# A change to a kernel

A Trainium2 kernel in raw Bass. Each change is traced through the code before it is run; then its result is given, and at the end why.

## The inputs

From the reference program:

~~~python
D_MODEL = 2048
BATCH = 1
SEQ = 256
DEPTH = 2
HEAD_DIM = 128
DN_HEADS = 6
DN_CONV = 4
DN_CHUNK = 64
POOL_WINDOWS = (2, 4, 8, 16)
POOL_GROUPS = 4
POOL_GROUP_DIM = 128
SWA_HEADS = 6
SWA_KV_HEADS = 2
SWA_WINDOW = 128
SWA_BLOCK = 128
ROPE_THETA = 10000.0
D_FF = 5632
FFN_CONV = 3
NORM_EPS = 1e-6
DN_W = DN_HEADS * HEAD_DIM
POOL_W = POOL_GROUPS * POOL_GROUP_DIM
SWA_W = SWA_HEADS * HEAD_DIM
SWA_KV_W = SWA_KV_HEADS * HEAD_DIM
MIX_W = DN_W + POOL_W + SWA_W
IN_SIZES = (3 * DN_W, DN_W, DN_HEADS, DN_HEADS, POOL_W, SWA_W, SWA_KV_W, SWA_KV_W)
IN_W = int(sum(IN_SIZES))
IN_OFFSETS = tuple(int(v) for v in np.cumsum(IN_SIZES)[:-1])
kernel_name = "hybrid_parallel_heads_deltanet_pool_swa"
_drawn_inputs = setup_inputs
def setup_inputs(seed: int = 0) -> dict:
    key = jax.random.key(seed)
    ks = jax.random.split(key, 24)
    f32 = jnp.float32
    def nrm(k, shape, scale):
        return jax.random.normal(k, shape, f32) * scale
    def gain(k, shape):
        return 1.0 + 0.02 * jax.random.normal(k, shape, f32)
    x = jax.random.normal(ks[0], (BATCH, SEQ, D_MODEL), f32)
    offs = jax.random.randint(ks[1], (BATCH, 1), 0, 1024)
    positions = (offs + jnp.arange(SEQ)[None, :]).astype(jnp.int32)
    dt = jnp.exp(jax.random.uniform(ks[2], (DEPTH, DN_HEADS), f32, math.log(1e-3), math.log(1e-1)))
    return {
        "x": x,
        "positions": positions,
        "norm_mix_pre": gain(ks[3], (DEPTH, D_MODEL)),
        "w_in": nrm(ks[4], (DEPTH, D_MODEL, IN_W), D_MODEL ** -0.5),
        "dn_conv_w": nrm(ks[5], (DEPTH, DN_CONV, 3 * DN_W), DN_CONV ** -0.5),
        "dn_a_log": jnp.log(jax.random.uniform(ks[6], (DEPTH, DN_HEADS), f32, 1.0, 16.0)),
        "dn_dt_bias": dt + jnp.log(-jnp.expm1(-dt)),
        "dn_norm_w": gain(ks[7], (DEPTH, HEAD_DIM)),
        "pool_w": nrm(ks[8], (DEPTH, POOL_GROUPS, POOL_GROUP_DIM, POOL_GROUP_DIM), POOL_GROUP_DIM ** -0.5),
        "pool_scale": gain(ks[9], (DEPTH, POOL_W)),
        "swa_sinks": nrm(ks[10], (DEPTH, SWA_HEADS), 1.0),
        "w_out": nrm(ks[11], (DEPTH, MIX_W, D_MODEL), MIX_W ** -0.5),
        "norm_mix_post": gain(ks[12], (DEPTH, D_MODEL)),
        "norm_ffn_pre": gain(ks[13], (DEPTH, D_MODEL)),
        "ffn_w_up": nrm(ks[14], (DEPTH, D_MODEL, 2 * D_FF), D_MODEL ** -0.5),
        "ffn_conv_w": nrm(ks[15], (DEPTH, FFN_CONV, 2 * D_FF), FFN_CONV ** -0.5),
        "ffn_conv_b": nrm(ks[16], (DEPTH, 2 * D_FF), 0.01),
        "ffn_w_down": nrm(ks[17], (DEPTH, D_FF, D_MODEL), D_FF ** -0.5),
        "norm_ffn_post": gain(ks[18], (DEPTH, D_MODEL)),
    }
def setup_inputs(seed=0):
    import zlib
    import numpy as np
    out = dict(_drawn_inputs(seed))
    spreads = {}
    factors = {'dn_norm_w': 3.948, 'pool_scale': 3.342, 'ffn_conv_b': 4.825, 'norm_ffn_post': 3.385}
    for name, (base, spread) in spreads.items():
        noise = np.random.default_rng([zlib.crc32(name.encode()), seed]).standard_normal(out[name].shape)
        drawn = base * np.exp(spread * noise) if base else spread * noise
        out[name] = jnp.asarray(drawn.astype(out[name].dtype))
    for name, factor in factors.items():
        out[name] = (out[name] * factor).astype(out[name].dtype)
    return out
~~~

## The kernel

This version passes the check below. Parts that the changes do not touch are left out, as marked.

~~~python
from contextlib import ExitStack
import concourse.bass as bass
import itertools
import numpy as np
from concourse import mybir
F32 = mybir.dt.float32
F32R = mybir.dt.float32r
I32 = mybir.dt.int32
ALU = mybir.AluOpType
ACT = mybir.ActivationFunctionType
AX = mybir.AxisListType
P = 128
D = 2048
T = 256
TT = T // P
KT = D // P
# ... lines 17 to 21 left out
CH = 64
NG = 3
# ... lines 24 to 28 left out
FT = FF // P
# ... lines 30 to 39 left out
NBA = 2 * DN_H
GW_ALL = KT * NBA + P - NBA
# ... lines 42 to 47 stand in the diff
T_SQ, T_POOL, T_DN, T_QKV, T_Z, T_SK, T_SV = 0, 6, 10, 16, 34, 40, 42
OUT_TILES = [T_SQ, T_SQ + 2, T_SQ + 4, T_DN, T_DN + 2, T_POOL, T_POOL + 2, T_DN + 4]
# ... lines 50 to 53 left out
OUT_SUBS = ([("c2", x) for x in range(EARLY)] + [("c3", x) for x in range(SOON)]
            + [(kind, x) for x in range(EARLY) for kind in (("k0", "k1") if x < SOON else ("k0", "k1", "c3"))]
# ... lines 56 to 62 stand in the diff
TURNED = tuple([(a, 0), (b, 0)] + [(bank, n) for bank in rest for n in range(2)]
               for a, b, rest in ((1, 0, (5, 6, 7, 3, 4, 6, 7)), (0, 4, (3, 6, 7, 1, 5, 6, 7))))
ALL_PLACES = {n: n for n in range(16)}
FILL_SWA = dict(scores=8, turned=4, out=4)
FILL_FULL = dict(turned=8, normed=2, products=2, n_turned=1, residual=(1, 1, 1, 1, 1), step=(1, 1, 1, 1, 2), uw=2,
# ... lines 68 to 73 stand in the diff
R_DNW = R_PS + NPOOL
R_ONE = R_DNW + 1
# ... lines 76 to 103 left out
def trunk(nc, a, out):
    with ExitStack() as ctx:
# ... lines 106 to 108 left out
        def sem(name):
            if name not in used:
                used[name] = ctx.enter_context(nc.semaphore(name))
            return used[name]
        x = sb("x", [P, TT, D])
        h_both = sb("h_both", [P, KT, 2, T], F32R)
        h_hi, h_lo = h_both[:, :, 0, :], h_both[:, :, 1, :]
        raw = sb("raw", [P, 2, 4096])
        w_hi = sb("w_hi", [P, 5, 1024], F32R)
        w_lo = sb("w_lo", [P, 5, 1024], F32R)
# ... lines 119 to 121 left out
        gate_rows = sb("gate_rows", [P, T])
        act_t = sb("act_t", [P, FT, T])
# ... lines 124 to 138 left out
        inv_rms = sb("inv_rms", [P, T])
        scaled = sb("scaled", [P, 2, 2, T])
        gate_half = scaled[:, 0, 0, :]
        ps = ctx.enter_context(nc.psum_tensor("ps", [P, 8, 512], F32))
# ... lines 143 to 146 left out
        inv_pair = inv_rms[:].unsqueeze(1).broadcast_to([P, 2, T])
# ... lines 148 to 162 left out
        def places(i, c):
# ... lines 164 to 183 left out
        w_up = a["ffn_w_up"].rearrange("l (k p) n -> l p k n", p=P)
        w_out = a["w_out"].rearrange("l (k p) n -> l p k n", p=P)
# ... lines 186 to 191 stand in the diff
            return slice(l, l + 1)
        def own(q, s):
            return 4 if s == 0 and q in (1, P_UP) else s
        def slot(l, q):
            return (l + q) % 2
        def landed_by(l, q, j=0):
            extra = 48 * min(max((q - P_OUT) // 2 + 1, 0), N_OUT // 2)
            return 16 * ((l * (PAIRS - 1) + q - 1) // 2 + 1) + 48 * (N_OUT // 2) * l + 16 * j + extra
# ... lines 200 to 206 stand in the diff
            eng.wait_ge(s, value)
# ... lines 208 to 227 left out
        A_PAIRS = N_IN + N_UP
        def sub_count(l, q, j=0):
            return l * SUBS + (8 if q == 1 else 12 if q == 0 else 8 * j + (4 * q + 8))
# ... lines 231 to 245 left out
        def swa_act(act, l, kv, more, last, begin):
            v = l * SWA_KV + kv + 1
            act.wait_ge(sem("v_turned"), v)
            act.activation(v_tok, ps[:, 2, 0:T], ACT.Copy).then_inc(sem("v_tok_ready"), 1)
            more(0)
            begin(-1)
            act.wait_ge(sem("max_ready"), v)
            for i in range(REP):
                for b in range(2):
                    pr = prob[:, i, 0:P] if b == 0 else prob[:, i, P:3 * P]
                    act.activation(pr, pr, ACT.Exp, bias=soft[:, 1, i, b:b + 1],
                                   accum_out=soft[:, 3, i, b:b + 1])
            act.activation(soft[:, 2], soft[:, 2], ACT.Exp).then_inc(sem("exps_done"), 1)
            more(1, 2, 3)
            act.wait_ge(sem("p_turned"), v)
            for i in range(REP):
                ins = act.activation(prob_t[:, i, :], ps[:, 5 + i, 0:3 * P], ACT.Copy)
            ins.then_inc(sem("prob_t_ready"), 1)
            more(4)
            begin(0)
            more(5)
            last()
            more(6, 7)
# ... lines 269 to 274 left out
        def silu_qkv(act, l, g, ahead=0, parts=(0, 1, 2)):
            bufs = ((0, T_QKV), (1, T_QKV + DN_H), (2, T_QKV + 2 * DN_H))
            hold(act, sem("dn_tapped"), l * 9 + 3 * g + (3 * ahead + parts[-1] + 1))
            for dst, t0 in (bufs[i] for i in parts):
                two = act_t[:, bass.ds(2 * g + (2 * ahead + t0), 2), :].rearrange("p a (t c n) -> p a t c n", t=2, c=2)
                act.activation(places(dst, 0), two[:, :, :, 0, :], ACT.Silu)
                act.activation(places(dst, 1), two[:, :, :, 1, :], ACT.Silu).then_inc(sem("dn_silued"), 1)
        def delta_act(act, l, g, more, begin, ahead, last=False):
# ... lines 283 to 290 left out
            hold(act, sem("evacuated"), l * A_PAIRS + 4 * g + (P_GROUP + 4 + 2))
# ... lines 292 to 325 left out
            for c in range(2):
                r = slice(CH * (1 - c), CH * (2 - c))
                act.activation(o_m[r, :], ps[r, state_bank(c), :], ACT.Copy).then_inc(sem("o_copied"), 1)
# ... lines 329 to 353 left out
        def rope_dve(dve, l, kv):
# ... lines 355 to 357 left out
            for src, c0, n in ((q3, 0, 3), (k1, 3, 1)):
# ... lines 359 to 361 left out
                dve.tensor_tensor(roped[:, c0:c0 + n, :], src, cos_t[:].unsqueeze(1).broadcast_to([P, n, T]),
# ... lines 363 to 369 stand in the diff
                                     const[:, C_SWA:C_SWA + 3 * P].unsqueeze(1).broadcast_to([P, REP, 3 * P]),
                                     ALU.mult, ALU.add)
            dve.drain()
            dve.tensor_reduce(soft[:, 0, :, 0], prob[:, :, 0:P], AX.X, ALU.max)
            dve.tensor_reduce(soft[:, 0, :, 1], prob[:, :, P:3 * P], AX.X, ALU.max)
            dve.drain()
            sinks = heads_all[:, l, 2, 3 * kv:3 * kv + 3].unsqueeze(2).broadcast_to([P, REP, 2])
            dve.tensor_tensor(soft[:, 0], soft[:, 0], sinks, ALU.max)
            dve.drain()
            dve.tensor_scalar(soft[:, 1], soft[:, 0], -1.0, None, ALU.mult)
            dve.tensor_tensor(soft[:, 2], sinks, soft[:, 0], ALU.subtract)
            dve.drain().then_inc(sem("max_ready"), 1)
            more(0)
            taps(-1)
            dve.wait_ge(sem("exps_done"), v)
            dve.tensor_tensor(soft[:, 3], soft[:, 3], soft[:, 2], ALU.add)
            dve.drain()
            dve.reciprocal(soft[:, 3], soft[:, 3])
            dve.drain()
            for b, sl in ((0, slice(0, P)), (1, slice(P, 3 * P))):
                n = P * (b + 1)
# ... lines 391 to 398 stand in the diff
            taps(0)
            dve.wait_ge(sem("pv_done"), v)
            dve.tensor_copy(act_t[:, T_SQ + 3 * kv:T_SQ + 3 * kv + 2, :].rearrange("p a n -> p (a n)"), ps[:, 3, :])
# ... lines 402 to 409 stand in the diff
            dve.tensor_copy(gate_g[:], gate[:, :, bass.ds(2 * g, 2), :].rearrange("p v h t -> p v (h t)"))
# ... lines 411 to 431 left out
            dve.drain().then_inc(sem("scaled"), 1)
# ... lines 433 to 449 left out
            dve.tensor_tensor(mats(low_m), ident.unsqueeze(1).broadcast_to([P, 4, P]), mats(pw), ALU.subtract)
# ... lines 451 to 458 stand in the diff
            for k in range(5):
                more(4 + k)
                if 1 <= k < DN_TAPS:
                    taps(0, (k,))
                dve.wait_ge(sem("inv_product"), 5 * v - 4 + k)
                for c in range(2):
                    dve.scalar_tensor_tensor(chunk(inv, c), chunk(inv, c), 2.0, chunk(ps[:, STEP_BANKS[c], :], c),
                                             ALU.mult, ALU.subtract).then_inc(sem("inv_ready"), 1)
                dve.drain()
                if k == 0:
# ... lines 469 to 476 stand in the diff
            more(10)
# ... lines 478 to 484 stand in the diff
                for h in range(2):
                    m, b = 2 * h + t, c ^ h
                    r = slice(CH * b, CH * (b + 1))
                    dve.wait_ge(sem("ws_done"), 8 * v - 7 + 2 * n + h)
                    dve.tensor_tensor(v_new[r, h * P:(h + 1) * P], mats(u_m)[r, m, :],
                                      mats(ps[r, state_bank(b), :])[:, m, :],
                                      ALU.subtract).then_inc(sem("v_new_ready"), 1)
# ... lines 492 to 497 left out
                if n < 3:
                    for h in range(2):
                        dve.wait_ge(sem("state_add"), 6 * v - 5 + 2 * n + h)
                        sh = state[:, h * P:(h + 1) * P]
                        dve.scalar_tensor_tensor(sh, sh, gate_g[:, 5 + (c ^ h), 2 * h + t:2 * h + t + 1],
                                                 ps[:, 3 + 4 * h, 0:P], ALU.mult,
                                                 ALU.add).then_inc(sem("state_ready"), 1)
# ... lines 505 to 511 left out
            dve.scalar_tensor_tensor(vec[:, 8, :], vec[:, 8, :], 1.0 / HD, vec[:, 4, :], ALU.mult, ALU.add)
            dve.drain().then_inc(sem("o_ms"), 1)
            more(13 if last else 12)
            dve.wait_ge(sem("o_rs"), v)
# ... lines 516 to 522 stand in the diff
            for c in range(2):
                dve.scalar_tensor_tensor(made[:, 0, :, c, :], o_of[:, 0, :, 1 - c, :], par_all[:, l, R_DNW:R_DNW + 1],
# ... lines 525 to 535 left out
        def swa_pe(pe, l, kv, more):
            v = l * SWA_KV + kv + 1
            pe.wait_ge(sem("swa_out"), v)
            pe.wait_ge(sem("evacuated"), l * A_PAIRS + 5)
# ... lines 540 to 558 left out
            for i in range(REP):
                bank, c = 3 + i // 2, (i % 2) * T
                pt = prob_t[:, i, :]
                pe.matmul(ps[:, bank, c:c + P], v_tok[:, 0:P], pt[:, 0:P], start=i != 1, stop=True,
                          skip_group_check=True)
                pe.matmul(ps[:, bank, c + P:c + T], v_tok[:, 0:P], pt[:, P:2 * P], start=False, stop=False,
                          skip_group_check=True)
# ... lines 566 to 576 left out
        def delta_pe(pe, l, g, more, fill, tail=None, begin=False):
# ... lines 578 to 634 left out
            for n in range(4):
# ... lines 636 to 638 left out
                for h in range(2):
                    m, b = 2 * h + t, c ^ h
                    pe.wait_ge(sem("state_ready"), 8 * v - 7 + 2 * n + h)
                    pe.matmul(ps[:, state_bank(b), m * P:(m + 1) * P],
                              wq[:, m, 2 * b:2 * b + 2, :].rearrange("p c n -> p (c n)"),
                              state[:, h * P:(h + 1) * P], start=True, stop=False,
                              skip_group_check=True).then_inc(sem("ws_done"), 1)
# ... lines 646 to 653 left out
                for h in range(2):
                    m, b = 2 * h + t, c ^ h
                    cols = slice(m * P + CH * b, m * P + CH * (b + 1))
                    ins = pe.matmul(ps[rows_of(1 - h), state_bank(b), m * P:(m + 1) * P], attn[rows_of(h), cols],
                                    v_new[rows_of(h), h * P:(h + 1) * P], start=False, stop=True,
                                    skip_group_check=True)
# ... lines 660 to 689 left out
        def _(sp):
# ... lines 691 to 694 left out
            def first_pair(s):
                dst, src = raw_a[:, 1, 4 * s:4 * s + 4, :], w_in[0, :, 4 * s:4 * s + 4, HEAD[0][0]:HEAD[0][0] + 256]
# ... lines 697 to 703 left out
            def pair(l, q, j, dst, src):
# ... lines 705 to 768 left out
        def _(pool):
# ... lines 770 to 778 left out
            def windows(l):
                hold(pool, sem("evacuated"), l * A_PAIRS + (N_IN + 2))
                hold(pool, sem("uw_done"), NG * l + NG)
# ... lines 782 to 786 left out
                for i in range(1, NPOOL):
                    src, dst = win[i % 2], win[(i + 1) % 2]
# ... lines 789 to 808 left out
        def _(act):
            def hi(l, q, j=0):
                for s in range(4):
                    hi_part(l, q, j, s)
            def hi_part(l, q, j, s):
                if s == 0:
# ... lines 815 to 821 stand in the diff
                    act.drain()
                act.activation(squares[:, c, :], x[:, t, c * 512:(c + 1) * 512], ACT.Square,
                               accum_out=small[:, 8 + 4 * t + c:9 + 4 * t + c]).then_inc(sem("pre_sq"), 1)
            def gate_hi(l):
                act.wait_ge(sem("gates_in"), 16 * l)
                act.activation(gw_hi[:], gw[:], ACT.Copy).then_inc(hi_done, 4)
# ... lines 828 to 840 left out
            def post_norm(l, f, hi_next):
                q_last = P_DOWN + N_DOWN - 1 if f else P_OUT + N_OUT - 1
                def square(t, c):
                    if t == 1 and (c % 2 == 1 if f else c > 0):
                        act.wait_ge(sub_used, sub_count(l, q_last) - (3 - c))
# ... lines 846 to 862 left out
            def x_hi(l, q, j, k, subs=None):
                act.wait_ge(sub_used, l * SUBS + 8 * j + (4 * q if subs is None else subs + 4))
                act.activation(h_hi[:, 2 * (q % 2):2 * (q % 2) + 2, :], act_t[:, bass.ds(k, 2), :],
                               ACT.Copy).then_inc(sem("x_hi_done"), 1)
            def out_x_hi(l, xp):
                act.activation(h_hi[:, 2 * xp:2 * xp + 2, :], act_t[:, OUT_TILES[xp]:OUT_TILES[xp] + 2, :],
                               ACT.Copy).then_inc(sem("x_hi_done"), 1)
# ... lines 870 to 877 left out
            act.nop().then_inc(hi_done, 4)
            for l in range(DEPTH):
                if l == 0:
                    for s in range(4):
# ... lines 882 to 885 left out
                        act.activation(w_hi[:, own(1, s), :], raw[:, 1, s * 1024:(s + 1) * 1024],
                                       ACT.Copy).then_inc(hi_done, 1)
# ... lines 888 to 891 left out
                    act.activation(gw_hi[:], gw[:], ACT.Copy).then_inc(sem("first_gw_hi"), 1)
                    for t in range(TT):
                        for c in range(4):
                            x_squares(l, 0, t, c)
# ... lines 896 to 902 stand in the diff
                                       ACT.Copy).then_inc(sem("gate_half"), 1)
# ... lines 904 to 907 left out
                    if q == 4:
# ... lines 909 to 918 stand in the diff
                    for i in range(2):
                        ins = act.activation(act_t[:, bass.ds(tile + (T_QKV + i), 1), :].rearrange("p a n -> p (a n)"),
                                             scaled[:, q % 2, i, :], ACT.Copy,
                                             scale=par_all[:, l, bass.ds(tile + (R_DNC + 3 * DN_TILES + i), 1)])
                    ins.then_inc(sem("conv_begun"), 1)
                for kv in range(SWA_KV):
                    q = P_GROUP + 2 * kv
                    def begin(i):
                        if 0 <= 2 * kv + i < 3:
                            conv_begin(q + i, DN_H * (2 * kv + i), 2 * kv + i + 1)
                    def first_silu():
                        if kv + 1 == SWA_KV:
# ... lines 931 to 946 stand in the diff
                            out_x_hi(l, xp)
                delta_act(act, l, NG - 1, more_last, lambda i: None, lambda parts: None, True)
# ... lines 949 to 960 left out
                def ffn_half(l, j, ab):
                    act.wait_ge(sub_used, sub_count(l, P_UP + ab, j))
                    act.activation(half[:, ab], up_pair(ab, T), ACT.Copy).then_inc(sem("half_out"), 1)
# ... lines 964 to 991 left out
        def _(dve):
            def lo(l, q, j=0):
                for s in range(4):
# ... lines 995 to 1002 stand in the diff
                dve.drain()
                dve.tensor_scalar(small[:, ms + t:ms + t + 1], small[:, ssq + 16 + t:ssq + 17 + t], 1.0 / D, EPS,
                                  ALU.mult, ALU.add).then_inc(sem(kind + "_ms"), 1)
# ... lines 1006 to 1008 left out
            def gate_lo(l):
                dve.wait_ge(hi_done, l * SUBS + 4)
                dve.tensor_tensor(gw_lo[:], gw[:], gw_hi[:].bitcast(F32), ALU.subtract).then_inc(lo_done, 4)
            def h_low(l, f, col, b):
                for k in (2 * b, 2 * b + 1):
                    dve.wait_ge(sem("h_hi_done"), 32 * l + (16 * f + (k if b == 0 else 2 * b + 1) + 1))
                    dve.scalar_tensor_tensor(h_lo[:, k, :], turned(f, k), par_all[:, l, col + k:col + k + 1],
                                             h_hi[:, k, :].bitcast(F32), ALU.mult,
                                             ALU.subtract).then_inc(sem("h_lo_done"), 1)
# ... lines 1018 to 1028 left out
            def update_first(l, f):
                dve.wait_ge(sem("post_rs"), 4 * l + (2 * f + 2))
                for i, name in enumerate(("x_first", "x_new1")):
                    xc = x[:, 1, 256 * i:256 * (i + 1)]
                    dve.scalar_tensor_tensor(xc, h_tok[:, 1, 256 * i:256 * (i + 1)], small[:, 45:46], xc,
                                             ALU.mult, ALU.add).then_inc(sem(name), 1)
# ... lines 1035 to 1099 left out
                dve.wait_ge(sem("x_hi_done"), l * (N_OUT + N_DOWN) + f * N_OUT + 2 * j + (m + 1))
# ... lines 1101 to 1104 left out
                dve.wait_ge(sem("x_hi_done"), l * (N_OUT + N_DOWN) + xp + 1)
# ... lines 1106 to 1149 left out
            for l in range(DEPTH):
# ... lines 1151 to 1153 left out
                def rows(q):
                    return ps[:, q % 2, :].rearrange("p (a n) -> p a n", a=2)
                def copy_out(q, tile, j=0):
# ... lines 1157 to 1168 stand in the diff
                        dve.tensor_tensor(gate_rows[0:NBA, :], gate_rows[0:NBA, :], inv_rms[0:NBA, :], ALU.mult)
                        dve.drain()
# ... lines 1171 to 1174 left out
                        dve.drain().then_inc(sem("evacuated"), 1)
# ... lines 1176 to 1189 left out
                    if i == 2:
                        gates_dve(dve, l)
# ... lines 1192 to 1206 stand in the diff
                    for k in some:
                        if k > 1:
                            dve.drain()
                        for i in range(2):
                            y = act_t[:, bass.ds(tile + (T_QKV + i), 1), k:T].rearrange("p a n -> p (a n)")
                            tap = par_all[:, l, bass.ds(tile + (R_DNC + (3 - k) * DN_TILES + i), 1)]
                            ins = dve.scalar_tensor_tensor(y, scaled[:, q % 2, i, 0:T - k], tap, y,
                                                           ALU.mult, ALU.add)
                    if DN_TAPS - 1 in some:
# ... lines 1216 to 1244 stand in the diff
                        w = win[(g + 1) % 2][:, g, 16:]
                        dve.scalar_tensor_tensor(w, w, 1.0 / WINDOWS[g], act_t[:, T_POOL + g, :], ALU.mult,
                                                 ALU.subtract)
                    dve.drain().then_inc(sem("pooled"), 1)
                def more_last(*places):
                    for place in places:
# ... lines 1251 to 1259 stand in the diff
                    if u == 9:
# ... lines 1261 to 1267 left out
                def taps(l, j, ab):
                    dve.wait_ge(sem("half_out"), l * N_UP + 2 * j + (ab + 1))
                    dve.tensor_tensor(summed[:, ab], up_pair(ab, 0), half[:, ab],
                                      ALU.add).then_inc(sem("evacuated"), 1)
# ... lines 1272 to 1313 left out
        def _(pe):
# ... lines 1315 to 1320 left out
                    part_a(l, q, j, n, s)
# ... lines 1322 to 1328 stand in the diff
                k, c = 4 * s + kk, 256 * kk + 128 * i
                pe.matmul(ps[:, up_bank(q - P_UP, i), :], w_hi[:, own(q, s), c:c + P],
                          h_both[:, k, :, :].rearrange("p a n -> p (a n)"), start=k == 0, stop=False,
                          skip_group_check=True)
# ... lines 1333 to 1336 left out
            def part_up(l, q, j, n, s):
                if s == 0:
                    pe.wait_ge(sem("evacuated"), l * A_PAIRS + 2 * j + (n + 1))
                pe.wait_ge(lo_done, l * SUBS + 8 * j + (4 * q + s + 9))
# ... lines 1341 to 1345 left out
                ins.then_inc(sub_used, 1)
            def both_tiles(q, s, kk):
                k = 4 * s + kk
                for i in range(2):
                    c = 256 * kk + 128 * i
# ... lines 1351 to 1362 stand in the diff
                hold(pe, sem("h_lo_done"), 32 * l + (16 * f + k + 1))
# ... lines 1364 to 1397 left out
                pe.wait_ge(sem("evacuated"), l * A_PAIRS + 2)
# ... lines 1399 to 1408 left out
                pe.wait_ge(sem("evacuated"), l * A_PAIRS + (N_IN + 1))
# ... lines 1410 to 1426 left out
            def gate_pair(l):
# ... lines 1428 to 1430 left out
                for k in range(KT):
# ... lines 1432 to 1434 left out
                    ins = pe.matmul(ps[:, GATE_BANK, 0:T], gw_lo[:, c], h_hi[:, k, :], start=False, stop=k == KT - 1,
                                    skip_group_check=True)
                ins.then_inc(sub_used, 4)
            def gate_turn(l):
                pe.wait_ge(sem("evacuated"), l * A_PAIRS + 4)
# ... lines 1440 to 1446 left out
            def pair_b(l, q, j, m, f, first):
                pe.wait_ge(sem("x_lo_done"), l * (N_OUT + N_DOWN) + f * N_OUT + 2 * j + (m + 1))
                for s in range(4):
                    if first and f == 1 and s == 2:
                        hold(pe, sem("evacuated"), l * A_PAIRS + (N_IN + N_UP + 2))
                    pe.wait_ge(lo_done, l * SUBS + 8 * j + (4 * q + s + 9))
                    half, k = s // 2, 2 * (q % 2) + s % 2
                    for t in range(TT):
                        tok = slice(t * P, (t + 1) * P)
                        for c in range(2):
                            dst = ps[:, bank_of(1, t, 2 * half + c), :]
                            w, wl = (v[:, s, 512 * c:512 * (c + 1)] for v in (w_hi, w_lo))
                            ins = three(dst, h_hi[:, k, tok], h_lo[:, k, tok], w, wl, first and s % 2 == 0)
                    ins.then_inc(sub_used, 1)
            def out_tile(l, u, t, k, c, at_c):
                _, s, kind, xp = out_sub(u)
                tok, cols = slice(t * P, (t + 1) * P), slice(512 * at_c, 512 * (at_c + 1))
                return three(ps[:, bank_of(0, t, c), :], h_hi[:, 2 * xp + k, tok], h_lo[:, 2 * xp + k, tok],
# ... lines 1465 to 1473 stand in the diff
                if k == 1 and t == 1:
                    ins.then_inc(sub_used, 1)
            def out_rest(l):
                hold(pe, sem("pool_out"), l + 1)
                for u in range(N_SOON, 4 * N_OUT - 4):
# ... lines 1479 to 1485 left out
                    pe.wait_ge(lo_done, l * SUBS + (4 * q + s + 9))
                    for t in range(TT):
                        for c in range(2):
                            if u == N_SOON and t == 1 and c == 1:
                                hold(pe, sem("delta_out"), l * NG + NG + 1)
                            ins = out_tile(l, u, t, int(kind[1]), c, c)
                    ins.then_inc(sub_used, 1)
            def out_last(l):
                q = P_OUT + N_OUT - 1
                pe.wait_ge(sem("x_lo_done"), l * (N_OUT + N_DOWN) + N_OUT)
                for t in range(TT):
                    for c in range(4):
                        for k in range(2):
                            s, i = (k, c) if c < 2 else (c, k)
                            if t == 0 and (c == 0 or c > 1 and k == 0):
                                pe.wait_ge(lo_done, l * SUBS + (4 * q + s + 9))
                            ins = out_tile(l, 4 * N_OUT - 4 + s, t, k, c, i)
                        if t == 1 and c > 0:
                            ins.then_inc(sub_used, 2 if c == 1 else 1)
                        else:
                            ins.then_inc(sem("bank_done"), 1)
            def pair_b_last(l, q, j, m, f):
                pe.wait_ge(sem("x_lo_done"), l * (N_OUT + N_DOWN) + f * N_OUT + 2 * j + (m + 1))
                for t in range(TT):
                    tok = slice(t * P, (t + 1) * P)
                    for c in range(4):
                        for k in range(2):
# ... lines 1513 to 1515 left out
                            kk = 2 * (q % 2) + k
# ... lines 1517 to 1530 left out
            pe.nop().then_inc(sub_used, 4)
# ... lines 1532 to 1541 left out
            for l in range(DEPTH):
# ... lines 1543 to 1552 left out
                        gates_pe(pe, l)
                def more_of(q, j, halves):
# ... lines 1555 to 1561 stand in the diff
                delta_pe(pe, l, 0, None, None, begin=True)
                with pe.Fori(0, NG - 1) as g:
                    delta_pe(pe, l, g, more_of(P_GROUP + 4, 2 * g, 32), FILL_FULL)
                def more_last():
                    left = iter(range(32 + 4 * N_SOON))
# ... lines 1567 to 1573 stand in the diff
                delta_pe(pe, l, NG - 1, more_last(), FILL_LAST, lambda: pool_pe(pe, l))
                out_rest(l)
# ... lines 1576 to 1606 left out
~~~

## The check

Each version is built for the chip and then run in the instruction-level simulator with its race detector on. The run must end, and the outputs must be finite and agree with the reference within bounds. A version can fail by a data race, a semaphore race, a deadlock, NaN or inf, wrong values, a read of memory that it has not written, or a refusal by the build. The simulator fills memory that was never written with NaN and refuses most reads of bytes that still belong to an earlier tile.

## Change 1, to the kernel above

~~~diff
--- before.py
+++ after.py
@@ -42,6 +42,7 @@
 N_IN, N_OUT, N_UP, N_DOWN = 20, KT // 2, 2 * FT // 2, FT // 2
 P_IN, P_OUT, P_UP, P_DOWN = 0, N_IN, N_IN + N_OUT, N_IN + N_OUT + N_UP
 PAIRS = P_DOWN + N_DOWN
+N_TILES = 2 * (N_IN - 2)
 SUBS = 4 * PAIRS
 HEAD = [(COL_SK, 40), (COL_SV, 42), (COL_SQ, 0), (COL_SQ + 256, 2), (COL_SQ + 512, 4)]
 P_GROUP, P_POOL = 6, 18
@@ -56,7 +57,7 @@
             + [(kind, x) for x in range(EARLY, 8) for kind in ("k0", "k1", "c2", "c3")])
 LAST = ((0, 0), (0, 1), (0, 2), (1, 0), (1, 1), (0, 3), (1, 2), (1, 3))
 X_REST = {12: 5, 14: 6, 16: 7}
-X_FREE = [0, 0, 1, 1, 2]
+X_FREE = [2, 2, 2, 2, 3]
 X_ACT = {6: 0, 7: 1, 8: 2, 9: 3, 10: 4}
 X_DVE = {5: 0, 6: 1, 7: 2, 8: 3, 9: 4}
 BANKS = (((2, 3, 0, 4), (6, 7, 1, 5)), ((1, 5, 0, 2), (6, 7, 3, 4)))
@@ -68,6 +69,12 @@
                  states=(0.5, 0.5, 0.5, 0.5), steps=(0.5, 0.5, 0.5), out=2.5, end=0)
 FILL_LAST = dict(turned=7, normed=2, products=2, n_turned=1, residual=(1, 1, 1, 1, 1), step=(1, 1, 1, 1, 1), uw=2,
                  states=(0.5, 0.5, 0.5, 0.5), steps=(0.5, 0.5, 0.5), out=2.5, end=2)
+HALVES_SWA = {1: (0, 0), 3: (0, 1), 5: (1, 0), 7: (1, 1)}
+HALVES_FULL = {1: (0, 0), 2: (0, 1), 5: (1, 0), 7: (1, 1), 9: (2, 0), 11: (2, 1), 13: (3, 0), 15: (3, 1)}
+HALVES_LAST = {1: (0, 0), 4: (0, 1), 6: (1, 0), 7: (1, 1)}
+SUMS_SWA = {3: (0, 1), 5: (1, 0), 7: (1, 1)}
+SUMS_FULL = {1: (0, 0), 2: (0, 1), 5: (1, 0), 6: (1, 1), 8: (2, 0), 11: (3, 0), 15: (3, 1)}
+SUMS_LAST = {1: (0, 0), 5: (1, 0)}
 FEW_LATER = {0: 0, 1: 1, 3: 2, 4: 3, 5: 4, 7: 5, 8: 6, 9: 7, 10: 8, 11: 9, 12: 10, 14: 11, 15: 12}
 FEW_PLACES = {0: 0, 1: 1, 3: 2, 4: 3, 6: 4, 8: 5, 9: 6, 10: 7, 11: 8, 12: 9, 13: 10, 14: 11, 15: 12}
 R_PRE, R_FFN, R_DNC, R_PS = 0, KT, 2 * KT, 2 * KT + DN_TAPS * DN_TILES
@@ -186,6 +193,10 @@
         w_down = a["ffn_w_down"].rearrange("l (k p) n -> l p k n", p=P)
         raw_a = raw[:, :, :].rearrange("p s (k n) -> p s k n", n=256)
         raw_b = raw[:, :, :].rearrange("p s (k n) -> p s k n", n=D)
+        def tile_halves(q, i):
+            return scaled[:, 1, i, :] if q < P_GROUP else gate_rows[:]
+        def tile_count(l, q, j, i):
+            return N_TILES * l + 4 * j + (2 * (q - 2) + i + 1)
         landed = [sem("landed0"), sem("landed1")]
         hi_done, lo_done, sub_used = sem("hi_done"), sem("lo_done"), sem("sub_used")
         def at(l):
@@ -200,7 +211,17 @@
         def out_sub(u):
             kind, xp = OUT_SUBS[u]
             return P_OUT + u // 4, u % 4, kind, xp
+        def by_tile(q):
+            return 1 < q < P_OUT
+        def first_row(q, s):
+            return 8 * (1 - s % 2 if q == P_OUT - 1 and s < 2 else s % 2)
+        def weight_part(buf, q, s):
+            w = buf[:, own(q, s), :]
+            return w.rearrange("p (k n) -> p k n", n=P) if by_tile(q) else w
         def raw_part(l, q, s):
+            if by_tile(q):
+                i, k = s // 2, first_row(q, s)
+                return raw_a[:, slot(l, q), k:k + 8, i * P:(i + 1) * P]
             n = s % 2 * 2 + s // 2 if q >= P_DOWN else s
             return raw[:, slot(l, q), n * 1024:(n + 1) * 1024]
         def hold(eng, s, value):
@@ -363,7 +384,7 @@
                                   ALU.mult)
             dve.drain()
             dve.tensor_tensor(roped, roped, rope_x, ALU.add).then_inc(sem("roped"), 1)
-        def swa_dve(dve, l, kv, more, finish, taps):
+        def swa_dve(dve, l, kv, more, sums, taps):
             v = l * SWA_KV + kv + 1
             dve.wait_ge(sem("scores_done"), v)
             dve.scalar_tensor_tensor(prob, ps[:, 3:6, 0:3 * P], QSCALE,
@@ -391,8 +412,8 @@
                 dve.tensor_tensor(prob[:, :, sl], prob[:, :, sl],
                                   soft[:, 3, :, b].unsqueeze(2).broadcast_to([P, REP, n]), ALU.mult)
             dve.drain().then_inc(sem("p_ready"), 1)
+            sums(0, 0)
             more(1, 2, 3)
-            finish(0)
             if kv + 1 < SWA_KV:
                 rope_dve(dve, l, kv + 1)
             more(4, 5)
@@ -402,8 +423,7 @@
             dve.tensor_copy(act_t[:, T_SQ + 3 * kv + 2, :], ps[:, 4, 0:T])
             dve.drain().then_inc(sem("swa_out"), 1)
             more(6, 7)
-            finish(1)
-        def delta_dve(dve, l, g, more, finish, taps, windowed=None, second=3):
+        def delta_dve(dve, l, g, more, sums, taps, windowed=None):
             v = l * NG + g + 1
             last = windowed is not None
             dve.drain()
@@ -451,8 +471,9 @@
             dve.wait_ge(sem("n_turned"), v)
             dve.tensor_tensor(mats(inv), mats(ps[:, 5, :]), ident.unsqueeze(1).broadcast_to([P, 4, P]),
                               ALU.add).then_inc(sem("inv_ready"), 2)
+            if last:
+                sums(0, 1)
             more(3)
-            finish(0)
             dve.tensor_tensor(mats(e2), mats(e2), upper.unsqueeze(1).broadcast_to([P, 4, P]), ALU.mult)
             dve.wait_ge(sem("eg_spread"), v)
             dve.tensor_tensor(qd_of, halves(q_s), halves(eg_row), ALU.mult)
@@ -469,8 +490,8 @@
                     dve.drain()
                     dve.wait_ge(sem("qk_done"), v)
                     dve.tensor_tensor(attn, ps[:, 7, :], e2, ALU.mult).then_inc(sem("attn_ready"), 1)
-                if k == second:
-                    finish(1)
+                if last and k == 1:
+                    sums(1, 1)
             more(9)
             taps(1)
             dve.memset(state, 0.0)
@@ -478,7 +499,8 @@
             dve.wait_ge(sem("w_done"), v)
             dve.tensor_copy(w_of, ps[:, 7, :].rearrange("p (m c n) -> p m c n", m=4, c=2))
             dve.drain().then_inc(sem("state_ready"), 2)
-            finish(2)
+            if not last:
+                sums(2, 1)
             dve.wait_ge(sem("u_copied"), v)
             for n in range(4):
                 t, c = n // 2, n % 2
@@ -516,7 +538,6 @@
             dve.wait_ge(sem("o_copied"), 2 * v)
             dve.tensor_tensor(mats(o_m), mats(o_m), over(vec[:, 9, :]), ALU.mult).then_inc(sem("o_ready"), 1)
             more(*((14, 15) if last else (13, 14, 15)))
-            finish(3)
             dve.wait_ge(sem("o_turned"), v + 1)
             made = act_t[:, bass.ds(2 * g + T_DN, 2), :].rearrange("p a (t c n) -> p a t c n", t=2, c=2)
             o_of, z_of = (ap.rearrange("p (a t c n) -> p a t c n", a=2, t=2, c=2) for ap in (ps[:, 7, :], z_s))
@@ -815,7 +836,12 @@
                     act.wait_ge(landed[slot(l, q)], landed_by(l, q, j))
                 if own(q, s) < 4:
                     act.wait_ge(sub_used, l * SUBS + 8 * j + (s + 1 if q == 1 else s + 5 if q == 2 else 4 * q + s + 1))
-                act.activation(w_hi[:, own(q, s), :], raw_part(l, q, s), ACT.Copy).then_inc(hi_done, 1)
+                act.activation(weight_part(w_hi, q, s), raw_part(l, q, s), ACT.Copy).then_inc(hi_done, 1)
+            def tile_half(l, q, j, i):
+                act.wait_ge(sub_used, sub_count(l, q, j) - 2 * (1 - i))
+                if q >= P_GROUP:
+                    act.wait_ge(sem("tile_out"), tile_count(l, q, j, i) - 1)
+                act.activation(tile_halves(q, i), ps[:, i, T:2 * T], ACT.Copy).then_inc(sem("tile_half"), 1)
             def x_squares(l, f, t, c):
                 wait_x(act, l, f, t, c)
                 if c == 0:
@@ -896,7 +922,10 @@
                 else:
                     pre_norm(l, 0, R_PRE)
                 for q in range(2, P_GROUP + 1):
-                    hi(l, q)
+                    for s in range(4):
+                        hi_part(l, q, 0, s)
+                        if q > 2 and s % 2 == 1:
+                            tile_half(l, q - 1, 0, s // 2)
                     if q == 2:
                         act.wait_ge(sub_used, sub_count(l, 0))
                         act.activation(gate_half[0:NBA, :], ps[0:NBA, GATE_BANK, T:2 * T],
@@ -909,10 +938,13 @@
                         gates_act(act, l)
                     if q == P_GROUP:
                         decays_act(act, l)
-                def more_of(q, j, part_at=ALL_PLACES):
+                def more_of(q, j, halves_at):
                     def more(*places):
-                        for n in (part_at[p] for p in places if p in part_at):
+                        for n in places:
                             hi_part(l, q + (n + 4) // 4, j, n % 4)
+                            if n in halves_at:
+                                pair, i = halves_at[n]
+                                tile_half(l, q + pair, j, i)
                     return more
                 def conv_begin(q, tile, count):
                     act.wait_ge(sem("conv_scaled"), l * 9 + count)
@@ -931,16 +963,19 @@
                             act.preload_act_table_set("silu_and_others")
                             act.wait_ge(sem("swa_out"), l * SWA_KV + SWA_KV + 1)
                             silu_qkv(act, l, 0)
-                    swa_act(act, l, kv, more_of(q, 0), first_silu, begin)
+                    swa_act(act, l, kv, more_of(q, 0, HALVES_SWA), first_silu, begin)
                 with act.Fori(0, NG - 1) as g:
                     def begin(i):
                         conv_begin(P_GROUP + 4 + i, 2 * g + (DN_H * i + 2), 3 * g + (4 + i))
-                    delta_act(act, l, g, more_of(P_GROUP + 4, 2 * g), begin, lambda parts: silu_qkv(act, l, g, 1, parts))
+                    delta_act(act, l, g, more_of(P_GROUP + 4, 2 * g, HALVES_FULL), begin, lambda parts: silu_qkv(act, l, g, 1, parts))
                 def more_last(*places):
                     for place in places:
                         if place in FEW_PLACES:
                             n = FEW_PLACES[place]
                             hi_part(l, P_POOL + (n + 4) // 4, 0, n % 4)
+                        if place in HALVES_LAST:
+                            pair, i = HALVES_LAST[place]
+                            tile_half(l, P_POOL + pair, 0, i)
                         if place in X_ACT:
                             xp = X_ACT[place]
                             act.wait_ge(sub_used, l * SUBS + 4 * (P_POOL + 1) + 5 + X_FREE[xp])
@@ -995,8 +1030,8 @@
                     lo_part(l, q, j, s)
             def lo_part(l, q, j, s):
                 dve.wait_ge(hi_done, l * SUBS + 8 * j + (4 * q + s + 1))
-                dve.tensor_tensor(w_lo[:, own(q, s), :], raw_part(l, q, s),
-                                  w_hi[:, own(q, s), :].bitcast(F32), ALU.subtract).then_inc(lo_done, 1)
+                dve.tensor_tensor(weight_part(w_lo, q, s), raw_part(l, q, s),
+                                  weight_part(w_hi, q, s).bitcast(F32), ALU.subtract).then_inc(lo_done, 1)
             def mean(kind, l, f, t, ssq, ms):
                 dve.tensor_reduce(small[:, ssq + 16 + t:ssq + 17 + t], small[:, ssq + 4 * t:ssq + 4 * t + 4], AX.X,
                                   ALU.add)
@@ -1157,12 +1192,27 @@
                     dve.wait_ge(sub_used, sub_count(l, q, j))
                     dve.tensor_tensor(act_t[:, bass.ds(tile, 2), :], rows(q), inv_pair,
                                       ALU.mult).then_inc(sem("evacuated"), 1)
+                def tile_sum(q, j, i, dst):
+                    dve.wait_ge(sem("tile_half"), tile_count(l, q, j, i))
+                    dve.tensor_tensor(dst, ps[:, i, 0:T], tile_halves(q, i), ALU.add).then_inc(sem("tile_out"), 1)
+                    dve.drain()
+                    ins = dve.tensor_tensor(dst, dst, inv_rms[:], ALU.mult)
+                    if i == 1:
+                        ins.then_inc(sem("evacuated"), 1)
+                def tile_copy(q, j, i, tile):
+                    tile_sum(q, j, i, act_t[:, bass.ds(tile + i, 1), :].rearrange("p a n -> p (a n)"))
+                def tile_scale(q, j, i):
+                    tile_sum(q, j, i, scaled[:, q % 2, i, :])
+                    if i == 1:
+                        dve.drain().then_inc(sem("conv_scaled"), 1)
                 for i, (_, tile) in enumerate(HEAD):
-                    lo(l, 2 + i)
+                    for s in range(4):
+                        lo_part(l, 2 + i, 0, s)
+                        if i > 0 and s % 2 == 1:
+                            tile_copy(1 + i, 0, s // 2, tile)
                     if i == 0:
                         inverse_rms(l, 0)
-                    copy_out(1 + i, tile)
-                    if i == 0:
+                        copy_out(1, tile)
                         dve.wait_ge(sem("gate_half"), l + 1)
                         dve.tensor_tensor(gate_rows[0:NBA, :], ps[0:NBA, GATE_BANK, 0:T], gate_half[0:NBA, :], ALU.add)
                         dve.drain()
@@ -1192,15 +1242,13 @@
                     if i == 3:
                         rope_dve(dve, l, 0)
                         decays_dve(dve, l)
-                def more_of(q, j, part_at=ALL_PLACES):
+                def more_of(q, j, sums_at, sums):
                     def more(*places):
-                        for n in (part_at[p] for p in places if p in part_at):
+                        for n in places:
                             lo_part(l, q + (n + 4) // 4, j, n % 4)
+                            if n in sums_at:
+                                sums(*sums_at[n])
                     return more
-                def conv_scale(q, j):
-                    dve.wait_ge(sub_used, sub_count(l, q, j))
-                    dve.tensor_tensor(scaled[:, q % 2], rows(q), inv_pair, ALU.mult).then_inc(sem("evacuated"), 1)
-                    dve.drain().then_inc(sem("conv_scaled"), 1)
                 def conv_taps(q, j, tile, begun, some=(1, 2, 3)):
                     if 1 in some:
                         dve.wait_ge(sem("conv_begun"), l * 9 + begun)
@@ -1216,29 +1264,28 @@
                         ins.then_inc(sem("dn_tapped"), 1)
                 for kv in range(SWA_KV):
                     q = P_GROUP + 2 * kv
-                    def finish(i):
-                        if 2 * kv + i < 3:
-                            conv_scale(q + i, 0)
+                    def sums(pair, i):
+                        if 2 * kv + pair < 3:
+                            tile_scale(q + pair, 0, i)
                         else:
-                            copy_out(q + i, T_Z)
+                            tile_copy(q + pair, 0, i, T_Z)
                     def taps(i):
                         if 0 <= 2 * kv + i < 3:
                             conv_taps(q + i, 0, DN_H * (2 * kv + i), 2 * kv + i + 1)
-                    swa_dve(dve, l, kv, more_of(q, 0), finish, taps)
+                    swa_dve(dve, l, kv, more_of(q, 0, SUMS_SWA, sums), sums, taps)
                 hold(dve, sem("gate_exp"), l + 1)
                 with dve.Fori(0, NG - 1) as g:
-                    def finish(i):
-                        q = P_GROUP + 4 + i
-                        if i < 3:
-                            conv_scale(q, 2 * g)
+                    def sums(pair, i):
+                        q = P_GROUP + 4 + pair
+                        if pair < 3:
+                            tile_scale(q, 2 * g, i)
                         else:
-                            copy_out(q, 2 * g + (T_Z + 2), 2 * g)
+                            tile_copy(q, 2 * g, i, 2 * g + (T_Z + 2))
                     def taps(i, some=(1, 2, 3)):
                         conv_taps(P_GROUP + 4 + i, 2 * g, 2 * g + (DN_H * i + 2), 3 * g + (4 + i), some)
-                    delta_dve(dve, l, g, more_of(P_GROUP + 4, 2 * g), finish, taps)
-                def finish(i):
-                    if i < 2:
-                        copy_out(P_POOL + i, T_POOL + 2 * i)
+                    delta_dve(dve, l, g, more_of(P_GROUP + 4, 2 * g, SUMS_FULL, sums), sums, taps)
+                def sums(pair, i):
+                    tile_copy(P_POOL + pair, 0, i, T_POOL + 2 * pair)
                 def windowed():
                     dve.wait_ge(sem("pool_sums"), l + 1)
                     for g in range(NPOOL):
@@ -1251,9 +1298,11 @@
                         if place in FEW_LATER:
                             n = FEW_LATER[place]
                             lo_part(l, P_POOL + (n + 4) // 4, 0, n % 4)
+                        if place in SUMS_LAST:
+                            sums(*SUMS_LAST[place])
                         if place in X_DVE:
                             out_x_lo(l, X_DVE[place])
-                delta_dve(dve, l, NG - 1, more_last, finish, lambda i, some=(): None, windowed, 1)
+                delta_dve(dve, l, NG - 1, more_last, sums, lambda i, some=(): None, windowed)
                 for u in range(9, 4 * N_OUT):
                     q, p, _, _ = out_sub(u)
                     lo_part(l, q, 0, p)
@@ -1322,7 +1371,7 @@
             def part_a(l, q, j, n, s):
                 if q < P_UP:
                     for kk in range(4):
-                        quarter_a(l, q, j, n, s, kk)
+                        quarter_a(l, q, j, s, kk)
                 else:
                     part_up(l, q, j, n, s)
             def up_high(q, s, kk, i):
@@ -1351,12 +1400,20 @@
                     ins = three(ps[:, q % 2, i * T:(i + 1) * T], w_hi[:, own(q, s), c:c + P], w_lo[:, own(q, s), c:c + P],
                                 h_hi[:, k, :], h_lo[:, k, :], k == 0 and i == 0)
                 return ins
-            def quarter_a(l, q, j, n, s, kk):
+            def quarter_a(l, q, j, s, kk):
+                i = s // 2
                 if kk == 0:
-                    if s == 0:
-                        pe.wait_ge(sem("evacuated"), l * A_PAIRS + 2 * j + (n + 1))
+                    if s % 2 == 0 and q > 2:
+                        pe.wait_ge(sem("tile_out"), tile_count(l, q - 1, j, i))
+                    elif s == 2:
+                        pe.wait_ge(sem("evacuated"), l * A_PAIRS + 3)
                     pe.wait_ge(lo_done, l * SUBS + 8 * j + (4 * q + s + 9))
-                ins = both_tiles(q, s, kk)
+                for n in (2 * kk, 2 * kk + 1):
+                    k, cols = first_row(q, s) + n, slice(n * P, (n + 1) * P)
+                    pe.matmul(ps[:, i, :], w_hi[:, s, cols], h_both[:, k, :, :].rearrange("p a n -> p (a n)"),
+                              start=n == 0 and s % 2 == 0, stop=False, skip_group_check=True)
+                    ins = pe.matmul(ps[:, i, 0:T], w_lo[:, s, cols], h_hi[:, k, :], start=False, stop=True,
+                                    skip_group_check=True)
                 if kk == 3:
                     ins.then_inc(sub_used, 1)
             def h_ready(l, f, k):
@@ -1465,9 +1522,9 @@
                              w_hi[:, s, cols], w_lo[:, s, cols], xp == 0 and k == 0)
             def out_quarter(l, u, k, t):
                 q, s, kind, xp = out_sub(u)
+                if u == 0 and k == 0:
+                    pe.wait_ge(sem("tile_out"), tile_count(l, P_POOL + 1, 0, t))
                 if k == 0 and t == 0:
-                    if u == 0:
-                        pe.wait_ge(sem("evacuated"), l * A_PAIRS + (N_IN + 2))
                     pe.wait_ge(sem("x_lo_done"), l * (N_OUT + N_DOWN) + xp + 1)
                     pe.wait_ge(lo_done, l * SUBS + (4 * q + s + 9))
                 ins = out_tile(l, u, t, k, int(kind[1]), k)
@@ -1555,7 +1612,7 @@
                     left = iter(range(2 * halves))
                     def more(count):
                         for n in itertools.islice(left, int(2 * count)):
-                            quarter_a(l, q + n // 16, j, q + n // 16, n // 4 % 4, n % 4)
+                            quarter_a(l, q + n // 16, j, n // 4 % 4, n % 4)
                     return more
                 for kv in range(SWA_KV):
                     swa_pe(pe, l, kv, more_of(P_GROUP + 2 * kv, 0, 16))
@@ -1567,7 +1624,7 @@
                     def more(count):
                         for n in itertools.islice(left, int(2 * count)):
                             if n < 32:
-                                quarter_a(l, P_POOL + n // 16, 0, P_POOL + n // 16, n // 4 % 4, n % 4)
+                                quarter_a(l, P_POOL + n // 16, 0, n // 4 % 4, n % 4)
                             else:
                                 out_quarter(l, (n - 32) // 4, n // 2 % 2, n % 2)
                     return more
~~~

### Trace

1. Hunks in order.
   - Constants: `N_TILES`=36, `X_FREE`, and the HALVES and SUMS tables.
   - Helpers: `tile_halves` (`scaled[:,1]` or `gate_rows`), `tile_count`, `by_tile`, `first_row`, `weight_part`, and a new `raw_part`.
   - `swa_dve` and `delta_dve`: `finish` becomes `sums`.
   - ACT: `tile_half` reads columns T:2T of bank i and increments `tile_half`.
   - DVE: `tile_sum` increments `tile_out`, and its multiply increments `evacuated` at i=1.
   - PE: `quarter_a` does one output tile per two parts in bank i. `out_quarter` waits on `tile_out`.

2. Arithmetic of one tile. The wide matmul adds w_hi·h_hi to columns 0:T and w_hi·h_lo to T:2T. The second matmul adds w_lo·h_hi to 0:T. `tile_sum` adds the halves, then multiplies by `inv_rms`. That is the previous three-product sum. `start=n == 0 and s % 2 == 0` occurs once per tile. The Trainium skill's PSUM page states that such a first matmul clears the written bits of the whole 2 KiB bank on the quadrants written, so columns T:2T start fresh too. The width is 512 fp32, exactly one bank.

3. Weight layout. `raw_a[:, slot, k:k+8, i*P:(i+1)*P]` is 8 by 128 = 1024 elements, and `weight_part` views 1024 elements as 8 by 128. Matmul slice n reads `n*P:(n+1)*P` against row `first_row+n`. For q=2: s=0 rows 0-7, s=1 rows 8-15 (tile 0), and s=2,3 the same for tile 1. For q=19: s=0 rows 8-15, s=1 rows 0-7, s=2 rows 0-7, s=3 rows 8-15. All 16 rows are covered once per tile.

4. Is `h_both` overwritten too early by `out_x_hi`? xp 0..3 overwrite rows 0-7, last read at (19, s=2). The wait is `4 * (P_POOL + 1) + 5 + X_FREE[xp]` = 81+2 = 83, and part (19,2) completes at 4·19+5+2 = 83. xp=4 overwrites rows 8,9 and waits for 84, which is (19,3). `out_x_lo` follows `x_hi_done`. Closed for these five; the waits for `X_REST` are not printed.

5. Tile counts. q=2, i=0 gives 1; q=9, i=1 gives 16. In the Fori with j=2g, q=10 gives 17+8g and q=13, i=1 gives 24+8g. At g=1 PE at q=10 waits `tile_count(l, 9, 2, 0)` = 23, which is q=13, i=0 of g=0: the last occupant of bank 0. After g=1 the total is 32; q=18 starts at 33 and q=19 ends at 36 = `N_TILES`.

6. Are all tiles summed once and in order? SWA: `sums(0, 0)`, then places 3, 5, 7. Full: places 1, 2, 5, 6, 8, explicit `sums(2, 1)`, then 11, 15. Last: place 1, explicit (0,1), place 5, explicit (1,1). Each pair has one i=1, so `evacuated` rises once per pair as before. The halves tables also list each tile once.

7. `evacuated` offset. `windows` waits N_IN+2 after 20 increments, which implies a standing offset of 2. Then q=1 gives 3, the gates 4, and q gives q+3. PE at q=2, s=2 waits for 3, so bank 1 has been read by `copy_out(1)`. Bank 0 has no wait at q=2, s=0. Its earlier visible user is the turned tile k=1, whose readers finish before q=1 can consume all of h. Whether `inverse_rms` reads bank 0 is in left-out lines.

8. Are the halves buffers reused too soon? For q<6, `tile_half` of (3,0) rewrites `scaled[:,1,0]`. It waits for sub (3,1), whose PE part began after `tile_out` of (2,0), so the earlier sum has read it. For q≥6 `gate_rows` is shared, and the explicit wait on count−1 orders it. The gate data in `gate_rows` predates the q=6 matmuls on PE; the lines of `gate_turn` are partly hidden. `gate_half` is `scaled[:,0,0]`, disjoint.

9. Conv buffer. `tile_scale(10)` writes `scaled[:,0]`. Its next overwrite, `sums(2, 0)` at place 8, comes after `taps(0,(k,))` for k=1..3 at places 5..7. In SWA kv=1, `sums(0, 0)` for q=8 follows the taps of q=6 in kv=0. Closed by the explicit DVE drains in between and the `conv_begun` wait. `scaled[:,1]` for q=7 is written after the sum of q=5.

10. Same-engine dependencies. The Trainium skill's VectorE page warns that a Vector read after write needs a wait or an intervening operation. `tile_sum` has `dve.drain()` between add and multiply. `tile_scale` ends in a drain that carries `conv_scaled`. For `tile_copy` the i=0 multiply is followed by the i=1 add and drain before `evacuated` rises.

11. SWA schedule for a cycle. ACT place 1: hi(7,1) waits for sub (6,1), then half (6,0). DVE `sums(0, 0)` waits for that half and stands after `p_ready`. ACT has the exps behind it, so it reaches place 1. ACT place 3, half (6,1), waits for `tile_out` of (6,0), which DVE gives before `more(1,2,3)`. DVE place 3 sums (6,1), releasing PE at (7, s=2) and `conv_scaled` for `begin(0)`. Places 5 and 7 repeat this. No cycle.

12. Last delta group for a cycle. `FILL_LAST` gives 14+4+4+2 = 24 quarters before the steps, then 26/28 in step 0 and 30/32 in step 1. ACT place 6 needs sub (19,1), `tile_out` of (18,1), and sub (19,2) = 28 quarters. Place 7 needs sub (19,3) = 32 quarters and `tile_out` of (19,0). DVE place 5 sums (19,0) before `out_x_lo(0)`, and `sums(1, 1)` follows the k=1 product. PE needs lo(19,3), given at place 4. The first out quarter is number 32, in step 2, after `sums(1, 1)` can run. These fit provided ACT's places 6 and 7 do not precede the residual copies of steps 0 and 1; those lines of `delta_act` are left out.

13. `out_quarter`: u=0, k=0, t=0 writes bank 0 (BANKS[0][0][2]) and t=1 writes bank 1. Each waits for tile t of q=19. Closed.

14. Raw reuse. `by_tile` parts s=2,3 now reread rows of the whole slot. Pairs in the inner phase are landed in 16s, one transfer each. SP's waits before an out piece enters the slot of q=18 are left out.

15. Legality. `tile_sum` has one PSUM input, `ps[:, i, 0:T]`; the other is SBUF from partition 0. The ACT copy is PSUM to SBUF. Removed names (`finish`, `second`, `conv_scale`, `part_at`) have no printed caller left.

16. Weighing. No printed line gives a fault. The riskiest new access is `gate_rows` rewritten by ACT per tile, closed by `act.wait_ge(sem("tile_out"), tile_count(l, q, j, i) - 1)`. The residual risks are a deadlock in the last group and a race on raw slots or bank 0 in unseen lines. The forecast is a pass.

Verdict before the run: it passes the check (chance of passing: 66 in 100).

### Result

The version passed the check. It also gave the right result on a Trainium2 chip.

## Why change 1 passed

A near version failed with a data race:

~~~text
RaceCondition: Single-core race (core 0)
READ(h_both) without proper synchronization with prior op WRITE(h_both) which is Activation instruction #266, but this READ is only synchronized with Activation instructions through #261.
Prior Instruction I-1146 : ACT Activation wait:S[sub_used]>=81 out=[dt.float32r@h_both_set:[[8192, 128], [512, 2], [1, 256]]] in=[dt.float32@act_t_set:[[11264, 128], [1, 512]], 0, 1, 0] func=ActivationFunctionType.Copy  update:S[x_hi_done]++1
[cut]
~~~

From that version to this one:

~~~diff
--- before.py
+++ after.py
@@ -58,5 +58,5 @@
 LAST = ((0, 0), (0, 1), (0, 2), (1, 0), (1, 1), (0, 3), (1, 2), (1, 3))
 X_REST = {12: 5, 14: 6, 16: 7}
-X_FREE = [0, 0, 1, 1, 2]
+X_FREE = [2, 2, 2, 2, 3]
 X_ACT = {6: 0, 7: 1, 8: 2, 9: 3, 10: 4}
 X_DVE = {5: 0, 6: 1, 7: 2, 8: 3, 9: 4}
@@ -214,4 +214,6 @@
         def by_tile(q):
             return 1 < q < P_OUT
+        def first_row(q, s):
+            return 8 * (1 - s % 2 if q == P_OUT - 1 and s < 2 else s % 2)
         def weight_part(buf, q, s):
             w = buf[:, own(q, s), :]
@@ -219,5 +221,5 @@
         def raw_part(l, q, s):
             if by_tile(q):
-                i, k = s // 2, 8 * (s % 2)
+                i, k = s // 2, first_row(q, s)
                 return raw_a[:, slot(l, q), k:k + 8, i * P:(i + 1) * P]
             n = s % 2 * 2 + s // 2 if q >= P_DOWN else s
@@ -1408,7 +1410,7 @@
                     pe.wait_ge(lo_done, l * SUBS + 8 * j + (4 * q + s + 9))
                 for n in (2 * kk, 2 * kk + 1):
-                    k, cols = 8 * (s % 2) + n, slice(n * P, (n + 1) * P)
+                    k, cols = first_row(q, s) + n, slice(n * P, (n + 1) * P)
                     pe.matmul(ps[:, i, :], w_hi[:, s, cols], h_both[:, k, :, :].rearrange("p a n -> p (a n)"),
-                              start=k == 0, stop=False, skip_group_check=True)
+                              start=n == 0 and s % 2 == 0, stop=False, skip_group_check=True)
                     ins = pe.matmul(ps[:, i, 0:T], w_lo[:, s, cols], h_hi[:, k, :], start=False, stop=True,
                                     skip_group_check=True)
~~~

The tightest place is the reuse of `h_both` rows for the output projection. Work is now ordered by tile, so `i = s // 2`, and each pair reads all 16 rows twice. At q=19, parts 2 and 3 read rows 0-7 and 8-15 for tile 1. `out_x_hi` overwrites rows 0-7 for xp 0-3 and rows 8-9 for xp 4. In the code, part (19, s) brings `sub_used` to 4·19+5+s, which is 81 to 84.

The near version kept `X_FREE = [0, 0, 1, 1, 2]`. Its message shows the ACT write waiting for `sub_used` >= 81, while (19,2) still had to read rows 0-7. The read is likely one of PE's matmuls there; the message names only the write. Both xp 0 and xp 1 wait for 81.

Now `X_FREE = [2, 2, 2, 2, 3]` gives 83 for rows 0-7 and 84 for rows 8-9, each the last reader's count. The rule is from the code and the message: a write must wait for the last reader.

`first_row` swaps only parts 0 and 1 of q=19, so it does not move those last reads. The new `start=n == 0 and s % 2 == 0` is needed with it: `k == 0` would clear the bank's written bits in part 1, halfway through tile 0.

The trace in hindsight. The forecast was right. Step 4 decided it: 83 for (19,2) and 84 for (19,3), recounted as 81+2 and 81+3. Step 3 gave the row order and step 2 the single start per tile. Step 16 named `gate_rows` as the riskiest access, while the near run failed on `h_both`, which step 4 had already closed. Steps 7, 8, 12 and 14 rested partly on left-out lines: bank 0 before q=2, `gate_turn`, the order inside `delta_act`, and SP's waits on the raw slots; the `X_REST` waits in step 4 did too. The checker's pass settles those doubts for the simulator only; the chip run shows only a right result there.

To carry over. When a loop is reordered so that each operand row is read in more than one part, recompute the last part that reads each row and compare it with every threshold, such as `X_FREE`, that lets another engine overwrite the row.
